# Final layer norm split across VectorE, GpSimd and ScalarE, with half-slot weight lows for the second MLP and an earlier, finer output store

A Trainium2 kernel in raw Bass, reviewed for correctness before it was run.

## The reference

~~~python
import math
import jax, jax.numpy as jnp
from jax import lax
import numpy as np
D_MODEL = 1024
BATCH = 1
SEQ = 512
DEPTH = 2
N_META = 16
N_EVEN = (DEPTH + 1) // 2
N_ODD = DEPTH // 2
S5_WIDTH = D_MODEL // 2
S5_GROUP = 16
S5_GROUPS = S5_WIDTH // S5_GROUP
S5_STATE = 64
S5_DT_MIN = 0.001
S5_DT_MAX = 0.1
SB_HEAD_DIM = 64
SB_WIDTH = D_MODEL // 2
SB_HEADS = SB_WIDTH // SB_HEAD_DIM
SB_BLOCK = 128
HG_WIDTH = D_MODEL
HG_DK = 128
HG_HEADS = HG_WIDTH // HG_DK
HG_DV = HG_WIDTH // HG_HEADS
HG_CHUNK = 64
D_FF = 4 * D_MODEL
IN_AB = S5_WIDTH + 3 * SB_WIDTH
IN_C = 4 * HG_WIDTH
ALPHA = (2.0 * DEPTH) ** 0.25
BETA = (8.0 * DEPTH) ** -0.25
LN_EPS = 1e-5
RMS_EPS = 1e-6
kernel_name = 'hybrid_s5_stickbreak_hgrn2_deepnorm_meta'
def layer_norm(x, g, b):
    xf = x.astype(jnp.float32)
    mu = jnp.mean(xf, axis=-1, keepdims=True)
    var = jnp.mean(jnp.square(xf - mu), axis=-1, keepdims=True)
    return (xf - mu) * lax.rsqrt(var + LN_EPS) * g + b
def s5_mixer(u, lam_re, lam_im, log_dt, b_re, b_im, c_re, c_im, d, w_glu, b_glu):
    bn, seq_len, _ = u.shape
    f32 = jnp.float32
    uf = u.astype(f32).reshape(bn, seq_len, S5_GROUPS, S5_GROUP)
    lam = lax.complex(lam_re.astype(f32), lam_im.astype(f32))
    dt = jnp.exp(log_dt.astype(f32))[:, None]
    lam_bar = jnp.exp(lam * dt)
    b_mat = lax.complex(b_re.astype(f32), b_im.astype(f32))
    b_bar = ((lam_bar - 1.0) / lam)[:, :, None] * b_mat
    bu = jnp.einsum('blgh,gph->blgp', uf.astype(jnp.complex64), b_bar)
    a = jnp.broadcast_to(lam_bar, (1, seq_len) + lam_bar.shape)
    def combine(left, right):
        a_l, s_l = left
        a_r, s_r = right
        return a_r * a_l, a_r * s_l + s_r
    _, states = lax.associative_scan(combine, (a, bu), axis=1)
    c_mat = lax.complex(c_re.astype(f32), c_im.astype(f32))
    y = jnp.real(jnp.einsum('blgp,ghp->blgh', states, c_mat)) + d.astype(f32) * uf
    y = jax.nn.gelu(y.reshape(bn, seq_len, S5_WIDTH))
    return y * jax.nn.sigmoid(y @ w_glu + b_glu)
def _stick_breaking_block(qb, kb, vb, start):
    z = jnp.einsum('bhqd,bhkd->bhqk', qb, kb)
    nq = qb.shape[2]
    nk = kb.shape[2]
    visible = jnp.arange(nk)[None, :] < (start + jnp.arange(nq))[:, None]
    log_keep = jnp.where(visible, jax.nn.log_sigmoid(-z), 0.0)
    later = lax.cumsum(log_keep, axis=3, reverse=True) - log_keep
    w = jnp.where(visible, jnp.exp(jax.nn.log_sigmoid(z) + later), 0.0)
    return jnp.einsum('bhqk,bhkd->bhqd', w, vb)
def stick_breaking_attention(q, k, v):
    bn, seq_len = q.shape[0], q.shape[1]
    f32 = jnp.float32
    q = q.astype(f32).transpose(0, 2, 1, 3) * (SB_HEAD_DIM ** -0.5)
    k = k.astype(f32).transpose(0, 2, 1, 3)
    v = v.astype(f32).transpose(0, 2, 1, 3)
    blocks = [(0, N_META)] + [(N_META + i * SB_BLOCK, SB_BLOCK)
                              for i in range((seq_len - N_META) // SB_BLOCK)]
    outs = [_stick_breaking_block(q[:, :, s:s + n], k[:, :, :s + n], v[:, :, :s + n], s)
            for s, n in blocks]
    o = jnp.concatenate(outs, axis=2)
    return o.transpose(0, 2, 1, 3).reshape(bn, seq_len, SB_HEADS * SB_HEAD_DIM)
def hgrn_lower_bound(gamma, layer):
    p = jax.nn.softmax(gamma.astype(jnp.float32), axis=0)
    return (jnp.cumsum(p, axis=0) - p[0])[layer]
def _to_chunks(t, n_chunks):
    bn, _, nh, dd = t.shape
    return t.reshape(bn, n_chunks, HG_CHUNK, nh, dd).transpose(1, 0, 3, 2, 4)
def hgrn2_mixer(q, f_pre, i_in, g, lb, norm_g):
    bn, seq_len, _ = q.shape
    f32 = jnp.float32
    f = lb + (1.0 - lb) * jax.nn.sigmoid(f_pre.astype(f32))
    log_f = jnp.log(f)
    k = 1.0 - f
    pad = HG_CHUNK - N_META
    n_chunks = (seq_len + pad) // HG_CHUNK
    def heads(t, dd):
        t = t.astype(f32).reshape(bn, seq_len, HG_HEADS, dd)
        return _to_chunks(jnp.pad(t, ((0, 0), (pad, 0), (0, 0), (0, 0))), n_chunks)
    qh, kh, vh, lh = heads(q, HG_DK), heads(k, HG_DK), heads(i_in, HG_DV), heads(log_f, HG_DK)
    causal = jnp.tril(jnp.ones((HG_CHUNK, HG_CHUNK), dtype=bool))
    def step(state, xs):
        qc, kc, vc, lc = xs
        b = jnp.cumsum(lc, axis=2)
        b_last = b[:, :, -1:, :]
        q_dec = qc * jnp.exp(b)
        scores = jnp.einsum('bhtd,bhsd->bhts', q_dec, kc * jnp.exp(-b))
        scores = jnp.where(causal, scores, 0.0)
        o = (jnp.einsum('bhts,bhse->bhte', scores, vc)
             + jnp.einsum('bhtd,bhde->bhte', q_dec, state))
        state = (jnp.exp(b_last[:, :, 0, :])[..., None] * state
                 + jnp.einsum('bhsd,bhse->bhde', kc * jnp.exp(b_last - b), vc))
        return state, o
    s0 = jnp.zeros((bn, HG_HEADS, HG_DK, HG_DV), f32)
    _, o = lax.scan(step, s0, (qh, kh, vh, lh))
    o = o.transpose(1, 0, 3, 2, 4).reshape(bn, seq_len + pad, HG_HEADS, HG_DV)[:, pad:]
    o = o * lax.rsqrt(jnp.mean(jnp.square(o), axis=-1, keepdims=True) + RMS_EPS)
    o = o * norm_g.astype(f32).reshape(HG_HEADS, HG_DV)
    return o.reshape(bn, seq_len, HG_WIDTH) * jax.nn.silu(g.astype(f32))
def setup_inputs(seed: int = 0) -> dict:
    key = jax.random.key(seed)
    ks = jax.random.split(key, 32)
    f32 = jnp.float32
    nrm = lambda k, shape, scale: jax.random.normal(k, shape, f32) * scale
    n_arange = jnp.pi * jnp.arange(S5_STATE, dtype=f32)
    return {
        'x': nrm(ks[0], (BATCH, SEQ, D_MODEL), 1.0),
        'meta': nrm(ks[1], (N_META, D_MODEL), 1.0),
        'w_in_ab': nrm(ks[2], (N_EVEN, D_MODEL, IN_AB), D_MODEL ** -0.5),
        's5_lam_re': -0.5 * jnp.exp(nrm(ks[3], (N_EVEN, S5_GROUPS, S5_STATE), 0.05)),
        's5_lam_im': n_arange + nrm(ks[4], (N_EVEN, S5_GROUPS, S5_STATE), 0.01),
        's5_log_dt': jax.random.uniform(ks[5], (N_EVEN, S5_GROUPS), f32,
                                        minval=math.log(S5_DT_MIN), maxval=math.log(S5_DT_MAX)),
        's5_b_re': nrm(ks[6], (N_EVEN, S5_GROUPS, S5_STATE, S5_GROUP), (2.0 * S5_GROUP) ** -0.5),
        's5_b_im': nrm(ks[7], (N_EVEN, S5_GROUPS, S5_STATE, S5_GROUP), (2.0 * S5_GROUP) ** -0.5),
        's5_c_re': nrm(ks[8], (N_EVEN, S5_GROUPS, S5_GROUP, S5_STATE), S5_STATE ** -0.5),
        's5_c_im': nrm(ks[9], (N_EVEN, S5_GROUPS, S5_GROUP, S5_STATE), S5_STATE ** -0.5),
        's5_d': nrm(ks[10], (N_EVEN, S5_GROUPS, S5_GROUP), 1.0),
        's5_w_glu': nrm(ks[11], (N_EVEN, S5_WIDTH, S5_WIDTH), S5_WIDTH ** -0.5),
        's5_b_glu': nrm(ks[12], (N_EVEN, S5_WIDTH), 0.01),
        'w_out_ab': nrm(ks[13], (N_EVEN, S5_WIDTH + SB_WIDTH, D_MODEL), BETA * (S5_WIDTH + SB_WIDTH) ** -0.5),
        'w_in_c': nrm(ks[14], (N_ODD, D_MODEL, IN_C), D_MODEL ** -0.5),
        'hgrn_gamma': nrm(ks[15], (DEPTH, HG_WIDTH), 0.1),
        'hgrn_norm_g': 1.0 + nrm(ks[16], (N_ODD, HG_WIDTH), 0.01),
        'w_out_c': nrm(ks[17], (N_ODD, HG_WIDTH, D_MODEL), BETA * HG_WIDTH ** -0.5),
        'ln_mix_g': 1.0 + nrm(ks[18], (DEPTH, D_MODEL), 0.01),
        'ln_mix_b': nrm(ks[19], (DEPTH, D_MODEL), 0.01),
        'mlp_w_up': nrm(ks[20], (DEPTH, D_MODEL, D_FF), D_MODEL ** -0.5),
        'mlp_b_up': nrm(ks[21], (DEPTH, D_FF), 0.01),
        'mlp_w_down': nrm(ks[22], (DEPTH, D_FF, D_MODEL), BETA * D_FF ** -0.5),
        'mlp_b_down': nrm(ks[23], (DEPTH, D_MODEL), 0.01),
        'ln_mlp_g': 1.0 + nrm(ks[24], (DEPTH, D_MODEL), 0.01),
        'ln_mlp_b': nrm(ks[25], (DEPTH, D_MODEL), 0.01),
    }
def reference(x, meta, w_in_ab, s5_lam_re, s5_lam_im, s5_log_dt, s5_b_re, s5_b_im, s5_c_re, s5_c_im,
              s5_d, s5_w_glu, s5_b_glu, w_out_ab, w_in_c, hgrn_gamma, hgrn_norm_g, w_out_c,
              ln_mix_g, ln_mix_b, mlp_w_up, mlp_b_up, mlp_w_down, mlp_b_down, ln_mlp_g, ln_mlp_b):
    bn = x.shape[0]
    h = jnp.concatenate([jnp.broadcast_to(meta.astype(x.dtype)[None], (bn, N_META, D_MODEL)), x], axis=1)
    seq_len = h.shape[1]
    for layer in range(DEPTH):
        if layer % 2 == 0:
            e = layer // 2
            proj = h @ w_in_ab[e]
            u = proj[..., :S5_WIDTH]
            qkv = proj[..., S5_WIDTH:].reshape(bn, seq_len, 3, SB_HEADS, SB_HEAD_DIM)
            a_out = s5_mixer(u, s5_lam_re[e], s5_lam_im[e], s5_log_dt[e], s5_b_re[e], s5_b_im[e],
                             s5_c_re[e], s5_c_im[e], s5_d[e], s5_w_glu[e], s5_b_glu[e])
            b_out = stick_breaking_attention(qkv[:, :, 0], qkv[:, :, 1], qkv[:, :, 2])
            mix = jnp.concatenate([a_out, b_out], axis=-1) @ w_out_ab[e]
        else:
            o_idx = layer // 2
            proj = h @ w_in_c[o_idx]
            q, f_pre, i_in, g = jnp.split(proj, 4, axis=-1)
            lb = hgrn_lower_bound(hgrn_gamma, layer)
            mix = hgrn2_mixer(q, f_pre, i_in, g, lb, hgrn_norm_g[o_idx]) @ w_out_c[o_idx]
        h = layer_norm(ALPHA * h + mix, ln_mix_g[layer], ln_mix_b[layer])
        hid = jnp.square(jax.nn.relu(h @ mlp_w_up[layer] + mlp_b_up[layer]))
        h = layer_norm(ALPHA * h + hid @ mlp_w_down[layer] + mlp_b_down[layer],
                       ln_mlp_g[layer], ln_mlp_b[layer])
    return h[:, N_META:, :]
_drawn_inputs = setup_inputs
def setup_inputs(seed=0):
    import zlib
    import numpy as np
    out = dict(_drawn_inputs(seed))
    spreads = {}
    factors = {'meta': 3.853,
     's5_lam_re': 64.0,
     's5_lam_im': 49.28,
     's5_log_dt': 51.136,
     's5_b_re': 64.0,
     's5_b_im': 64.0,
     's5_c_re': 64.0,
     's5_c_im': 64.0,
     's5_b_glu': 59.334,
     'hgrn_gamma': 3.03,
     'hgrn_norm_g': 46.612,
     'ln_mix_g': 3.787,
     'ln_mix_b': 3.706,
     'mlp_b_up': 7.979,
     'mlp_b_down': 22.504,
     'ln_mlp_g': 3.774,
     'ln_mlp_b': 3.601}
    for name, (base, spread) in spreads.items():
        noise = np.random.default_rng([zlib.crc32(name.encode()), seed]).standard_normal(out[name].shape)
        drawn = base * np.exp(spread * noise) if base else spread * noise
        out[name] = __import__('jax').numpy.asarray(drawn.astype(out[name].dtype))
    for name, factor in factors.items():
        out[name] = (out[name] * factor).astype(out[name].dtype)
    return out
~~~

## The kernel before

This version passed the check below.

Parts that the change does not touch are left out, as marked.

~~~python
from contextlib import ExitStack
import concourse.bass as bass
from concourse import mybir
ALU = mybir.AluOpType
ACT = mybir.ActivationFunctionType
F32 = mybir.dt.float32
F32R = mybir.dt.float32r
I32 = mybir.dt.int32
P = 128
D = 1024
KC = D // P
SEQ, NMETA = 512, 16
L = SEQ + NMETA
LH = L // 2
LPAD = 640
LEAD = 112
ALPHA = 4.0 ** 0.25
LN_EPS = 1e-5
RMS_EPS = 1e-6
SLOT = 2048
CH = 4
NCH = L // CH
NBLK = 5
NPAIR = 4
HGC = 9
GATE_MAX = 43.0
Z_MAX = 40.0
MAGIC = 12582912.0
TWO_PI = (6.28125, 0.0019350051879882812, 3.0199159819e-07)
INV_TWO_PI = 0.15915494309189535
RING = 3
STAGES = {}
# ... lines 33 to 45 left out
NSLOTS = _plan()
TOK = {"q0", "q1", "q2", "q3", "g", "out_c", *[f"{w}1{q}" for q in range(4) for w in ("up", "down")]}
IN_TMP = ["glu", "up00", "down00", "up10", "down10"]
LN_STAGE = ["out_ab", "down03", "out_c", "down13"]
QUADS = [f"up{layer}{q}" for layer in range(2) for q in range(1, 4)]
QUAD_SLOTS = [STAGES[name][0] + j for name in QUADS for j in range(4)]
QUAD_ORDER = [(0, 1), (0, 6), (0, 5), (0, 2), (0, 7),
# ... lines 53 to 55 left out
QUAD_BANKS = ((4, 5, 6), (7, 2, 3))
LOW_LN = {STAGES[name][0] + STAGES[name][1] + 2: n for n, name in enumerate(LN_STAGE[:3])}
HALF_OUT = {0: 0, 2: 4}
PIECES = {(0, 7): (0,), (1, 1): (1,), (1, 4): (2,), (1, 7): (3,)}
AFTER = {0: [("up00", 0), ("up00", 1), ("up00", 2), ("up00", 3)],
         1: [("f0", 0), ("f0", 1), ("q0", 0), ("q0", 1)],
         2: [("up10", 0), ("up10", 1), ("up10", 2), ("up10", 3)]}
AHEAD = {"up00": 2, "f0": 1, "q0": 1, "up10": 2}
# ... lines 64 to 76 left out
EMPTIED = _emptied()
FREE = 1
X = 4
T0 = (1, 3)
ZB = (4, 5, 6, 7, 0, 1)
GLU = STAGES["glu"][0]
RANK = {GLU: GLU + 1, GLU + 1: GLU}
G = STAGES["g"][0]
LOWS_DMA = [3, 4, 5]
LOWS_DVE = [1, 2, 6, 7, GLU + 1, GLU, *[STAGES[f"down0{q}"][0] + j for q in range(4) for j in range(2)],
            *range(G + 2, G + 6), *[STAGES[f"down1{q}"][0] + j for q in range(4) for j in range(2)]]
LOWS_POOL = [c for c in range(NSLOTS) if c and c not in LOWS_DVE and c not in LOWS_DMA and c not in QUAD_SLOTS]
FIRST_QUARTER = STAGES["up10"][0] + 3
QUARTER_LOWS = range(STAGES["q1"][0], G + 2)
V16 = [STAGES[f"i{p}"][0] for p in range(1, NPAIR)]
def products_before(k, m):
    done = [o for o in QUAD_ORDER if o[1] != 3]
    return len(done) * (k // 4) + done.index((k % 4, m)) + 1
def rank(c):
    return RANK.get(c, c)
def o_bank(i):
    return 2 + i % 2
def y_used(q):
    return 2 * (q + 1) + FREE
NROWS = 13
BIG = 1.0e30
UNIT_A = 432
UNIT = (UNIT_A, 400, 512)
NUNIT = 6 * NPAIR
GATES = {5: (0, 0), 7: (0, 1), 9: (1, 0), 11: (1, 1), 13: (2, 0), 15: (2, 1), 17: (3, 0), 19: (3, 1)}
GLU_HIGH = [4, 12, 16, 20]
GLU_LOW = [9, 14, 18, 22]
# ... lines 109 to 121 left out
def trunk(nc, x, meta, w_in_ab, s5_lam_re, s5_lam_im, s5_log_dt, s5_b_re, s5_b_im, s5_c_re, s5_c_im,
          s5_d, s5_w_glu, s5_b_glu, w_out_ab, w_in_c, hgrn_gamma, hgrn_norm_g, w_out_c,
          ln_mix_g, ln_mix_b, mlp_w_up, mlp_b_up, mlp_w_down, mlp_b_down, ln_mlp_g, ln_mlp_b, out):
    with ExitStack() as ctx:
        def sb(name, shape, dt=F32, where=ctx):
            return where.enter_context(nc.sbuf_tensor(name, shape, dt))
        def sem(name):
            return ctx.enter_context(nc.semaphore(name))
# ... lines 130 to 269 left out
        pb = ctx.enter_context(nc.psum_tensor("pb", [P, 8, 512], F32))
# ... lines 271 to 283 left out
        def width(name):
            return (L - start(name)) // 2
        def part(name, ap, a):
            z_ = start(name) + a * width(name)
            return ap[:, z_:z_ + width(name)]
# ... lines 289 to 308 left out
        def ln_bank(name, b):
            return pb[:, b:b + 2, 0:width(name)]
        def ln_part(name, b, a):
            return pb[:, b + a, 0:width(name)]
        rows_in = sem("rows_in")
# ... lines 314 to 329 left out
        tmp_free = sem("tmp_free")
        consts = sem("consts")
        att_consts = sem("att_consts")
        act_self = sem("act_self")
        dve_self = sem("dve_self")
        xt_done = sem("xt_done")
        xt_res = sem("xt_res")
        ready = sem("ready")
        xt_hi = sem("xt_hi")
        mix_hi = sem("mix_hi")
        mix_ready = sem("mix_ready")
        mix_last = sem("mix_last")
        out_half = sem("out_half")
        hid_ready = sem("hid_ready")
        summed = sem("summed")
        d_summed = sem("d_summed")
        sq_added = sem("sq_added")
        half_done = sem("half_done")
        half_tile = sem("half_tile")
        half_out = sem("half_out")
        ln_s1 = sem("ln_s1")
        ln_s2 = sem("ln_s2")
        s1_squared = sem("s1_squared")
        var_out = sem("var_out")
        guessed = sem("guessed")
# ... lines 355 to 503 left out
        def _(sp_):
            def free(c):
                for name, (s0, slots, t0, tiles) in STAGES.items():
                    if s0 <= c < s0 + slots:
                        sp_.wait_ge(tile_done, t0 + tiles * (c - s0 + 1) // slots)
            def load(c, src, kcs=KC):
                if c >= RING:
                    free(c - RING)
                sp_.dma_start(raw[:, c % RING, :].rearrange("p (k n) -> p k n", k=kcs), src).then_inc(w_in[c % RING], 16)
            def stream(name, w, width=256, kcs=KC, col0=0, skip=0):
                s0, slots, _, _ = STAGES[name]
# ... lines 515 to 517 left out
            xv = x[0].rearrange("(t p) d -> p t d", p=P)
            sp_.dma_start(meta_tok[:, :], meta).then_inc(x_in, 16)
            sp_.dma_start(x_tok[:, :, 0:D // 2], xv[:, :, 0:D // 2]).then_inc(x_in, 16)
            load(0, w_in_ab[0].rearrange("(k p) n -> p k n", p=P)[:, :, 0:256])
            sp_.dma_start(x_tok[:, :, D // 2:D], xv[:, :, D // 2:D]).then_inc(x_in_2, 16)
            load(1, w_in_ab[0].rearrange("(k p) n -> p k n", p=P)[:, :, 256:512])
            load(2, w_in_ab[0].rearrange("(k p) n -> p k n", p=P)[:, :, 512:768])
            for ri, src in enumerate([s5_b_re, s5_b_im]):
                sp_.dma_start(bb[:, ri], src[0].rearrange("(a s) p h -> (s p) a h", s=2)).then_inc(bc_in, 16)
            for ri, src in enumerate([s5_c_re, s5_c_im]):
                for dup in range(2):
# ... lines 529 to 534 left out
            load(GLU + 2, ab[:, :, 256:512])
            sp_.wait_ge(y_done, 4)
            load(GLU, s5_w_glu[0].rearrange("(k p) n -> p k n", p=P), 4)
            stream("out_ab", w_out_ab[0], skip=2)
            def mlp(layer):
                for q in range(4):
                    stream(f"up{layer}{q}", mlp_w_up[layer], col0=1024 * q)
                    stream(f"down{layer}{q}", mlp_w_down[layer][1024 * q:1024 * (q + 1), :])
            mlp(0)
            for p in range(NPAIR):
                stream(f"f{p}", w_in_c[0], col0=D + 256 * p)
                stream(f"q{p}", w_in_c[0], col0=256 * p)
                stream(f"i{p}", w_in_c[0], col0=2 * D + 256 * p)
            stream("g", w_in_c[0], col0=3 * D)
            stream("out_c", w_out_c[0])
            mlp(1)
            ov = out[0].rearrange("(t p) d -> p t d", p=P)
            sp_.wait_ge(ot_copied_act, 4)
            sp_.dma_start(ov[:, 0:2, :], o_tok[:, 0:2, :]).then_inc(out_sem, 16)
            sp_.wait_ge(ot_copied_act, 5)
            sp_.wait_ge(ot_copied, 1)
            sp_.dma_start(ov[:, 2:4, 0:512], o_tok[:, 2:4, 0:512]).then_inc(out_sem, 16)
            sp_.wait_ge(ot_copied_act, 6)
            sp_.dma_start(ov[:, 2, 512:D], o_tok[:, 2, 512:D]).then_inc(out_sem, 16)
            sp_.wait_ge(ot_copied, 2)
            sp_.dma_start(ov[:, 3, 512:D], o_tok[:, 3, 512:D]).then_inc(out_sem, 16)
            sp_.wait_ge(out_sem, 16 * 4)
        @block.gpsimd
        def _(pool):
            def low(c):
                if c in LOWS_POOL:
                    if c != FIRST_QUARTER:
                        pool.wait_ge(w_hi, rank(c) + 1)
                    if c in V16:
                        pool.wait_ge(v16_done, V16.index(c) + 1)
                    cuts = (0, SLOT)
                    if c in QUARTER_LOWS:
                        cuts = (0, SLOT // 4, SLOT // 2, 3 * SLOT // 4, SLOT)
                    elif c == FIRST_QUARTER:
                        cuts = (0, SLOT // 4, SLOT)
                    for k, (a, b) in enumerate(zip(cuts, cuts[1:])):
                        if c == FIRST_QUARTER:
                            pool.wait_ge(*((hi_quarter, 1) if k == 0 else (w_hi, rank(c) + 1)))
                        pool.tensor_tensor(wl[:, c % RING, a:b], raw[:, c % RING, a:b], wh[:, c % RING, a:b].bitcast(F32),
                                           ALU.subtract).then_inc(w_lo, 4 // (len(cuts) - 1))
            def low_dma(c):
                pool.wait_ge(w_neg, LOWS_DMA.index(c) + 1)
                pool.dma_start(wl[:, c % RING, :].rearrange("p (k n) -> p k n", k=KC),
                               w_in_ab[0].rearrange("(k p) n -> p k n", p=P)[:, :, 256 * c:256 * (c + 1)], accum_op=ALU.add).then_inc(w_lo_dma[c % RING], 16)
# ... lines 584 to 587 left out
            def low_piece(c, k):
                pool.wait_ge(w_hi, c + 1)
                q = slice(k * SLOT // 4, (k + 1) * SLOT // 4)
                ins = pool.tensor_tensor(wl[:, c % RING, q], raw[:, c % RING, q], wh[:, c % RING, q].bitcast(F32), ALU.subtract)
# ... lines 592 to 595 left out
            def lows_ln(n):
# ... lines 597 to 599 left out
                def add(m):
                    pool.wait_ge(squared, 9 * n + m + 1)
                    pool.wait_ge(sq_added, 6 * n + m - 1)
                    pool.tensor_tensor(flat(name, sqs[:, :]), flat(name, sqs[:, :]), flat(name, squares(m)),
# ... lines 604 to 613 left out
                if n < 3:
                    for a in range(2):
                        for m in range(KC):
                            pool.wait_ge(ln_out, 16 * n + 8 * a + m + 1)
                            pool.wait_ge(ln_hi, 16 * n + 8 * a + m + 1)
                            pool.tensor_tensor(part(name, hl[:, m, :], a), part(name, h[:, m, :], a),
                                               part(name, hh[:, m, :].bitcast(F32), a), ALU.subtract).then_inc(ready, 1)
                            if (a, m) in PIECES:
                                for k in PIECES[a, m]:
# ... lines 623 to 690 left out
                for w in "fqi":
                    lows(f"{w}{p}")
            def out_low(i):
                pool.wait_ge(mix_hi, 4 + i + 1)
                pool.tensor_tensor(ml[:, i, 16:L], (bc, lf)[i % 2][:, 16:L], mh[:, i, 16:L].bitcast(F32),
                                   ALU.subtract).then_inc(mix_ready, 1)
            for i in range(6):
                out_low(i)
            lows_ln(2)
            for name in ["up10", "down10", "up11", "down11", "up12", "down12", "up13"]:
                lows(name)
            lows_ln(3)
        @block.tensor
        def _(pe):
            def arrived(c):
                if c in LOWS_DMA:
                    pe.wait_ge(w_lo_dma[c % RING], 16 * (LOWS_DMA.index(c) // RING + 1))
                elif c in LOWS_DVE:
                    pe.wait_ge(w_lo_dve, LOWS_DVE.index(c) + 1)
                else:
                    pe.wait_ge(w_lo, 4 * LOWS_POOL.index(c) + 4)
            def begun(c):
                if c == FIRST_QUARTER:
                    pe.wait_ge(w_lo, 4 * LOWS_POOL.index(c) + 2)
                elif c == G + 5:
                    pe.wait_ge(out_half, 1)
                else:
                    arrived(c)
            def products(name, t, c, w0, rh, rl, first, last, hi=True, lo=True):
                lh, ll = wh[:, c % RING, w0:w0 + P], wl[:, c % RING, w0:w0 + P]
                bank = 2 * ((STAGES[name][2] + t) % 2)
                if name in ("glu", "out_ab") and t < 2:
                    bank += 4
                if name == "out_c" and t in (1, 2):
                    bank += 1
                todo = [(lh, rh)] if hi else []
                todo += [(lh, rl)] if lo else []
                todo += [(ll, rh)] if hi else []
# ... lines 729 to 742 left out
            def run(name, rh, rl, ready_=None, order=None, cols_=256, kcs=KC, first=0, between=None, norm=None, free=None, quarters=False, tile=0):
                s0, slots, t0, tiles = STAGES[name]
                per = tiles // slots
                for j in range(first, slots):
                    if not (quarters and j == 0):
                        begun(s0 + j)
                    for k in range(per):
# ... lines 750 to 752 left out
                        if free and j == first and k == 0:
                            pe.wait_ge(*free)
                        elif t0 + t >= 2:
                            pe.wait_ge(*free_bank(name, t))
                        if norm is not None and t == KC - 1:
                            last_tile(name, norm, rh, rl, s0 + j, lambda kc: kc * cols_ + k * P, order or range(kcs))
                            continue
                        for n, kc in enumerate(order or range(kcs)):
                            if j == 0 and k == 0 and ready_:
                                pe.wait_ge(*ready_(n))
                            if quarters and t == 0 and n % 2 == 0:
                                pe.wait_ge(w_first, n // 2 + 1)
                            if k == 0 and n == {FIRST_QUARTER: 2, G + 5: 4}.get(s0 + j, KC):
                                arrived(s0 + j)
                            mm = products(name, t, s0 + j, kc * cols_ + k * P, rh[:, kc, :], rl[:, kc, :], n == 0, n == kcs - 1)
                            if between and n < kcs - 1:
                                between(t, n)
                            if norm is not None and t == 4 and n == kcs // 2:
                                guess_mean(name, norm)
                        mm.then_inc(tile_done, 1)
                        if between:
                            between(t, kcs - 1)
            def ones_half(name, b, a, w, src, first, last):
                return pe.matmul(pb[:, b + a, 0:width(name)], w[:, :], part(name, src, a), start=first, stop=last)
            def guess_mean(name, n):
                pe.wait_ge(guess_in, n + 1)
# ... lines 779 to 791 left out
            def last_square(name, n, a):
                pe.wait_ge(squared, 9 * n + 8 + a)
                ones_half(name, 4, a, mean_w, tmq[:, 1, :], False, True).then_inc(ln_s2, 1)
            def last_tile(name, n, rh, rl, c, w0, order):
# ... lines 796 to 809 left out
            def run_after(n):
                tiles = AFTER[n]
                s0 = STAGES[tiles[0][0]][0]
                def part_products(k, a, kc, lo):
# ... lines 814 to 820 left out
                    return pe.matmul(o, ll, xh, start=False, stop=False, skip_group_check=True)
                def done(mm, a):
                    mm.then_inc(tile_done if a else half_tile, 1)
                arrived(s0)
# ... lines 825 to 1042 left out
            V_MID = {6: [(kernels, 1)], 8: [(inputs, 3), (outputs, 1)], 9: [(kernels, 2)]}
            V_STEPS = {0: [(turn_b, 0)], 1: [(inputs, 0)], 2: [(turn_b, 1)], 3: [(inputs, 1), (kernels, 0)],
# ... lines 1045 to 1296 left out
            for a in range(2):
                for kc in range(KC):
                    pe.wait_ge(ln_out, 48 + 8 * a + kc + 1)
                    if a and kc == 4:
                        pe.wait_ge(ot_copied_act, 2)
                    for t in (2 * a, 2 * a + 1):
                        mm = turn(kc, t)
# ... lines 1304 to 1310 left out
        def _(act):
# ... lines 1312 to 1314 left out
            def high(c):
                if c == FIRST_QUARTER:
                    act.wait_ge(w_in[c % RING], 16 * (c // RING + 1))
                    for q, done in ((slice(0, SLOT // 4), hi_quarter), (slice(SLOT // 4, SLOT), w_hi)):
                        act.activation(wh[:, c % RING, q], raw[:, c % RING, q], ACT.Copy).then_inc(done, 1)
                elif c < NSLOTS:
                    act.wait_ge(w_in[c % RING], 16 * (c // RING + 1))
                    act.activation(wh[:, c % RING, :], raw[:, c % RING, :], ACT.Copy).then_inc(w_hi, 1)
                if c in LOWS_DMA:
                    act.wait_ge(w_hi, c + 1)
                    act.activation(wl[:, c % RING, :], raw[:, c % RING, :], ACT.Copy, scale=-1.0).then_inc(w_neg, 1)
            def quad_high(k, part_):
                c = QUAD_SLOTS[k]
# ... lines 1328 to 1332 left out
                if part_ == "a2":
                    act.wait_ge(s1_summed, k + 1)
                    act.activation(high_[:, :, P:256], wide[:, :, P:256], ACT.Copy).then_inc(w_hi, 1)
                if part_[0] == "s":
                    i = int(part_[1]) - 2
# ... lines 1338 to 1518 left out
            def glu_high(k):
                q = slice(k * SLOT // 4, (k + 1) * SLOT // 4)
                if k == 0:
                    act.wait_ge(w_in[GLU % RING], 16 * (GLU // RING + 1))
                act.activation(wh[:, GLU % RING, q], raw[:, GLU % RING, q], ACT.Copy).then_inc(glu_hi if k < 3 else w_hi, 1)
            def softplus_0():
                act.wait_ge(z0_ready, 2)
# ... lines 1526 to 1583 left out
            def run_ln(n):
# ... lines 1585 to 1591 left out
                def square(m):
                    act.wait_ge(centred, 13 * n + (m + 1 if m < 4 else m + 5))
                    if m >= 2:
                        act.wait_ge(sq_added, 6 * n + m - 2)
                    act.activation(flat(name, squares(m)), flat(name, h[:, m, :]), ACT.Square).then_inc(squared, 1)
                def last_square(a):
                    act.wait_ge(centred, 13 * n + 12 + a)
                    act.wait_ge(sq_added, 6 * n + 5)
                    act.activation(part(name, tmq[:, 1, :], a), part(name, h[:, 7, :], a), ACT.Square).then_inc(squared, 1)
                def square_of_mean(a):
                    act.wait_ge(ln_s1, 2 * n + 1 + a)
                    act.activation(part(name, total[:, :], a), ln_part(name, 6, a), ACT.Square).then_inc(s1_squared, 1)
                def guess(a):
                    guess_inv_sqrt(ln_part(name, 4, a), part(name, tmq[:, 0, :], a), var_out, 2 * n + 1 + a)
                for t in range(KC - 1):
                    if t == 4:
                        act.wait_ge(summed, n + 1)
                        act.activation(flat(name, tmq_r[:, 0, :]), flat(name, total[:, :]), ACT.Copy).then_inc(guess_in, 1)
                        for m in range(4):
                            square(m)
                    if t >= 4:
                        square(t)
                    if (t + 1) % per == 0:
                        high(s0 + t // per + 2)
                high(s0 + slots + 1)
                def hi(m, a):
                    act.wait_ge(scaled, 16 * n + 8 * a + m + 1)
                    _, b = gain_shift(n, m)
                    act.activation(part(name, hh[:, m, :], a), part(name, h[:, m, :], a), ACT.Identity,
                                   bias=b).then_inc(ln_hi, 1)
                def shifted(m, a):
# ... lines 1623 to 1629 left out
                for a in range(2):
                    for m in range(KC):
                        if n < 3:
                            hi(m, a)
                        else:
                            shifted(m, a)
                        if n < 3 and m >= 1:
                            shifted(m - 1, a)
                        if n < 3 and m == KC - 1:
                            shifted(m, a)
                        if a == 0 and m == 1:
                            last_square(1)
                        if a == 0 and m == 2:
                            square_of_mean(1)
                        if a == 0 and m == 5:
                            guess(1)
                        if a == 0 and m == 7 and n < 3:
                            high(s0 + slots + 2)
                        if a and n in (0, 2) and m in (2, 3):
                            first_halves(2 * m - 4, ((1, 3), (0, 2))[m - 2])
                        if n == 3 and a == 0 and m == 7:
                            for k in range(4):
                                copy_out(k % 2, k // 2)
                if n == 3:
                    for g in range(2):
                        copy_out(2, g)
            def copy_out(t, g):
                act.wait_ge(ot_done, {(0, 0): 1, (1, 0): 2, (0, 1): 3, (1, 1): 4, (2, 0): 5, (2, 1): 7}[t, g])
                act.activation(o_tok[:, t, 512 * g:512 * (g + 1)], pb[:, out_bank(t, g), :], ACT.Copy).then_inc(ot_copied_act, 1)
            run_ln(0)
            def down(layer, q):
                name = f"down{layer}{q}"
                s0, _, t0, tiles = STAGES[name]
                k = 4 * QUADS.index(f"up{layer}{q + 1}")
                empty = into_tmp(name, ACT.Identity, lambda t: cols_b[:, 32 + 8 * layer + t:32 + 8 * layer + t + 1]) if q == 0 else None
                for t in range(tiles):
# ... lines 1666 to 1812 left out
            def take_g(n):
                act.wait_ge(tile_done, STAGES["g"][2] + n + 1)
                if n >= 2:
                    act.wait_ge(g_prod, n - 1)
                act.activation(tmp[:, n % 2, 16:L], dense("g", n), ACT.Copy).then_inc(emptied_by["act"], 1)
            def g_softplus(n):
                e = tmq[:, n % 2, 16:L]
# ... lines 1820 to 1852 left out
        def _(dve):
            me = Chain(dve, dve_self)
            lo = Chain(dve, low_self)
            TT, TS, STT = dve.tensor_tensor, dve.tensor_scalar, dve.scalar_tensor_tensor
# ... lines 1857 to 1861 left out
            def first_low(k):
                dve.wait_ge(w_hi, 1)
                q = slice(k * SLOT // 4, (k + 1) * SLOT // 4)
                TT(wl[:, 0, q], raw[:, 0, q], wh[:, 0, q].bitcast(F32), ALU.subtract).then_inc(w_first, 1)
            for kc in range(KC + 1):
                if kc < KC:
# ... lines 1868 to 1888 left out
            def low_piece(c, k, of):
                q = slice(k * SLOT // of, (k + 1) * SLOT // of)
                if c == GLU and k < 3:
                    dve.wait_ge(glu_hi, k + 1)
                elif k == 0 or c == GLU:
                    dve.wait_ge(w_hi, rank(c) + 1)
                ins = TT(wl[:, c % RING, q], raw[:, c % RING, q], wh[:, c % RING, q].bitcast(F32), ALU.subtract)
                if k < of - 1:
                    lo.step(ins)
                else:
                    lo.settle()
                    ins.then_inc(w_lo_dve, 1)
            def low(c):
                low_piece(c, 0, 1)
            def T(k):
                return pt[:, k, :]
            def step(ins):
                me.step(ins)
                me.settle()
            lr, li = cols_b[:, 0:16], cols_b[:, 16:32]
            dve.wait_ge(par_dve, 1)
            g0, g1 = cols_b[:, 56:64], cols_b[:, 64:72]
            step(TT(lbp[:, 0, :], g0, g1, ALU.max))
            step(TT(lbp[:, 1, :], g0, lbp[:, 0, :], ALU.subtract))
            step(TT(lbp[:, 2, :], g1, lbp[:, 0, :], ALU.subtract))
            dve.wait_ge(par_act, 1)
            TT(T(1), lr, T(0), ALU.mult).then_inc(par_dve, 1)
# ... lines 1916 to 1951 left out
            PR, PI = (lambda k: pw[:, 0, :, k]), (lambda k: pw[:, 1, :, k])
# ... lines 1953 to 1982 left out
            step(TT(bb[:, 1], u3, u4, ALU.add))
            def powers_times(o, k1, srcr, srci, neg, done, between=None):
                t = carve(scratch, 0, [16, k1, 16])
                pr, pi = (pw[:, k, :, 0:k1].unsqueeze(3).broadcast_to([P, 16, k1, 16]) for k in range(2))
# ... lines 1987 to 1994 left out
                if neg:
                    line1 = o[:, 1].rearrange("p a b c -> p (a b c)")
                    STT(line1, line1, -1.0, t.rearrange("p a b c -> p (a b c)"), ALU.mult, ALU.subtract).then_inc(done, 1)
                else:
                    TT(o[:, 1], o[:, 1], t, ALU.add).then_inc(done, 1)
                dve.wait_ge(done, 1)
            for g, ps in enumerate(halves_of):
                me.step(dve.memset(group[ps, g:g + 1], 1.0))
# ... lines 2003 to 2137 left out
            for m in range(6):
# ... lines 2139 to 2142 left out
                if 1 <= m < 5:
                    n = m - 1
                    dve.wait_ge(gate_ready, n + 1)
                    TT(by_token(uqk[:, n, :]), by_token(uqk[:, n, :]), in_chunks(tmp[:, (t0 + n) % 2, :]), ALU.mult).then_inc(glu_out, 1)
                    dve.wait_ge(glu_out, n + 1)
                    dve.sem_inc(tmp_free, 1)
# ... lines 2149 to 2173 left out
            def quad_low(k, part_):
# ... lines 2175 to 2182 left out
                if part_ == "a2":
                    dve.wait_ge(w_hi, rank(c) + 1)
                    dve.wait_ge(s_summed[0], k + 1)
                    TT(low_[:, :, P:256], wide[:, :, P:256], high_[:, :, P:256].bitcast(F32), ALU.subtract).then_inc(a2_lo, 1)
# ... lines 2187 to 2207 left out
            def residual(layer, q):
# ... lines 2209 to 2211 left out
                for t in range(tiles):
                    if q == 0:
                        hm = flat(name, h[:, t, :])
                        wait_tile(name, t)
                        STT(hm, hm, ALPHA, flat(name, tmp[:, (t0 + t) % 2, :]), ALU.mult, ALU.add).then_inc(tmp_free, 1)
                    else:
                        hc = cols(name, h[:, t, :])
# ... lines 2219 to 2236 left out
            def run_quads(name):
# ... lines 2238 to 2241 left out
                def u2(j):
# ... lines 2243 to 2245 left out
                    dve.wait_ge(hid_ready, 8 * (4 * int(name[2]) + int(name[3])) + 2 * (j - 1))
                    TT(part(name, y_rows(k, 0), 1), pb[:, QUAD_BANKS[j % 2][1], 0:w], m1_home(k, w), ALU.add).then_inc(u2_out, 1)
                def u3(j):
                    k = k0 + j
                    dve.wait_ge(product, products_before(k, 7))
                    TT(part(name, y_rows(k, 1), 1), pb[:, QUAD_BANKS[j % 2][1], 0:w], m1_home(k, w), ALU.add).then_inc(u3_out, 1)
                def c22(j):
                    k = k0 + j
# ... lines 2254 to 2257 left out
                def c21(j):
                    k = k0 + j
                    dve.wait_ge(product, products_before(k, 4))
                    TT(part(name, y_rows(k, 1), 0), pb[:, QUAD_BANKS[j % 2][1], 0:w], m1_home(k, w), ALU.add).then_inc(c21_out, 1)
                def c12(j):
                    k = k0 + j
# ... lines 2264 to 2311 left out
            def layer_norm(n, scale):
# ... lines 2313 to 2355 left out
                def variance(a):
                    dve.wait_ge(s1_squared, 2 * n + 1 + a)
                    dve.wait_ge(ln_s2, 2 * n + 1 + a)
                    STT(ln_part(name, 4, a), ln_part(name, 4, a), LN_EPS, part(name, total[:, :], a), ALU.add,
                        ALU.subtract).then_inc(var_out, 1)
                def settle_mean(m, a):
                    hp = part(name, h[:, m, :], a)
                    me.step(TT(hp, hp, ln_part(name, 6, a), ALU.subtract))
                def root(a):
                    inv_sqrt_banked(part(name, tmq[:, 0, :], a), ln_part(name, 4, a), 2 * n + 1 + a + (8 if n >= 2 else 0))
                def scale_(m, a):
                    me.settle()
                    g, _ = gain_shift(n, m)
                    hp = part(name, h[:, m, :], a)
                    STT(hp, hp, g, ln_part(name, 4, a), ALU.mult, ALU.mult).then_inc(scaled, 1)
                last_add(0)
                dve.wait_ge(squared, 9 * n + 7)
                dve.wait_ge(s1_squared, 2 * n + 1)
                for m in range(2):
                    settle_mean(m, 0)
                variance(0)
                settle_mean(2, 0)
                settle_mean(3, 0)
                root(0)
                for m in range(KC):
                    scale_(m, 0)
                    if m == 0:
                        last_add(1)
                    if m < 4:
                        settle_mean(m + 4, 0)
                    if m == 4:
                        variance(1)
                    if m >= 5:
                        settle_mean(m - 5, 1)
                settle_mean(3, 1)
                root(1)
                for m in range(KC):
                    scale_(m, 1)
                    if m < 4:
                        settle_mean(m + 4, 1)
            def hidden(name):
                t0 = STAGES[name][2]
                freed = 2 + tmp_before(name)
                for t in range(8):
                    if t == 4:
                        x_sums(name)
                    if t == 6:
                        low(STAGES[name][0] + 4)
                    par = (t0 + t) % 2
                    a = flat(name, tmq[:, par, :])
                    r = flat(name, rel[:, t, :] if name[-1] == "0" and t < 4 else tmp[:, par, :])
                    wait_tile(name, t)
                    me.step(TT(a, r, r, ALU.mult))
                    high_, low_ = (flat(name, part_[int(name[2])][:, t, :]) for part_ in (hidh, hidl))
                    TT(high_, r, r, ALU.mult).then_inc(tmp_free, 1)
                    me.settle()
                    dve.wait_ge(tmp_free, freed + t + 1)
                    TT(low_, a, high_.bitcast(F32), ALU.subtract).then_inc(hid_ready, 1)
            def mlp(layer):
                hidden(f"up{layer}0")
                low(STAGES[f"up{layer}0"][0] + 5)
                for q in range(3):
                    residual(layer, q)
# ... lines 2419 to 2432 left out
            def clamp(n):
                dve.wait_ge(tile_done, STAGES[f"f{n // 2}"][2] + n % 2 + 1)
                if n < 2:
# ... lines 2436 to 2440 left out
                    return
                TS(halves(tmp[:, n % 2, :]), dense(f"f{n // 2}", n % 2), -GATE_MAX, None, ALU.max).then_inc(emptied_by["dve"], 1)
            def f_scan(n):
                e = tmp[:, n % 2, :]
# ... lines 2445 to 2447 left out
            def f_keys(n):
                dve.wait_ge(f_exp, n * 2 + 2)
                me.settle()
                if n == 1:
                    step(dve.tensor_copy(elast[:, n, :], qd[:, n, 15:L:64]))
                    q_decayed(n)
                TT(kd[:, n, :], tmp[:, n % 2, :], tmq[:, n % 2, :], ALU.mult).then_inc(f_kd, 1)
                if n != 1:
                    step(dve.tensor_copy(elast[:, n, :], qd[:, n, 15:L:64]))
# ... lines 2457 to 2490 left out
            def g_clamp(n):
                dve.wait_ge(*emptied("g", n))
                TS(tmq[:, n % 2, 16:L], tmp[:, n % 2, 16:L], -GATE_MAX, None, ALU.max).then_inc(g_clamped, 1)
            def gate(n):
                e = tmq[:, n % 2, 16:L]
                dve.wait_ge(g_gate, n + 1)
                TT(e, e, tmp[:, n % 2, 16:L], ALU.mult).then_inc(g_prod, 1)
                dve.wait_ge(g_prod, n + 1)
                dve.wait_ge(normed, n + 1)
                if n >= 2:
                    dve.wait_ge(mix_ready, 4 + n - 1)
                STT((bc, lf)[n % 2][:, 16:L], on[:, n, 16:L], cols_b[:, 72 + n:73 + n], e, ALU.mult, ALU.mult).then_inc(ho, 1)
            def low_half(k):
                c, q = G + 5, slice(k * SLOT // 2, (k + 1) * SLOT // 2)
                dve.wait_ge(w_hi, rank(c) + 1)
                TT(wl[:, c % RING, q], raw[:, c % RING, q], wh[:, c % RING, q].bitcast(F32),
                   ALU.subtract).then_inc(w_lo_dve if k else out_half, 1)
            def out_low(i):
                dve.wait_ge(mix_hi, 4 + i + 1)
                TT(ml[:, i, 16:L], (bc, lf)[i % 2][:, 16:L], mh[:, i, 16:L].bitcast(F32), ALU.subtract).then_inc(mix_last, 1)
            clamp(0)
            clamp(1)
            for n in range(2):
                f_scan(n)
                f_keys(n)
                if n == 0:
                    q_decayed(n)
            dve.wait_ge(consts, 6)
            for p in range(1, NPAIR):
# ... lines 2520 to 2538 left out
            for n in range(8):
# ... lines 2540 to 2551 left out
                if n < 7:
                    g_clamp(n + 1)
                gate(n)
                if n == 1:
                    finish(6)
                if n == 3:
                    low(G + 3)
                if n == 4:
                    finish(7)
                    low(G + 4)
                if n == 7:
                    out_low(7)
                    low_half(0)
                    low_half(1)
            layer_norm(2, ALPHA)
            mlp(1)
            for g in range(2):
                dve.wait_ge(ot_done, 6 + 2 * g)
                dve.tensor_copy(o_tok[:, 3, 512 * g:512 * (g + 1)], pb[:, out_bank(3, g), :]).then_inc(ot_copied, 1)
_INS = ['x', 'meta', 'w_in_ab', 's5_lam_re', 's5_lam_im', 's5_log_dt', 's5_b_re', 's5_b_im', 's5_c_re', 's5_c_im',
        's5_d', 's5_w_glu', 's5_b_glu', 'w_out_ab', 'w_in_c', 'hgrn_gamma', 'hgrn_norm_g', 'w_out_c',
        'ln_mix_g', 'ln_mix_b', 'mlp_w_up', 'mlp_b_up', 'mlp_w_down', 'mlp_b_down', 'ln_mlp_g', 'ln_mlp_b']
def kernel(**inputs):
    import numpy as _np
    import concourse.bacc as _bacc
    from concourse import mybir as _mybir
# ... lines 2578 to 2580 left out
    for name in _INS:
        a = _np.ascontiguousarray(inputs[name])
        arrays[f"in_{name}"] = a
        args.append(nc.dram_tensor(f"in_{name}", a.shape, _mybir.dt.from_np(a.dtype), kind="ExternalInput").ap())
    args.append(nc.dram_tensor("out_h", (1, SEQ, D), F32, kind="ExternalOutput").ap())
# ... lines 2586 to 2589 left out
~~~

## The change

The change shortens the tail of the kernel. In the last layer norm, ScalarE copies the second half's mean into SBUF so that GpSimd can subtract it from rows 4 to 7 while VectorE handles rows 0 to 3. Output copies for the first two token tiles are interleaved with the second half's shifts, and the first store leaves after two copies instead of four. The half-slot low scheme used for `G + 5` is generalised to the first slot of `down10`, so TensorE can start on its first four contraction chunks sooner.

~~~diff
--- before.py
+++ after.py
@@ -86,8 +86,9 @@
 LOWS_DVE = [1, 2, 6, 7, GLU + 1, GLU, *[STAGES[f"down0{q}"][0] + j for q in range(4) for j in range(2)],
             *range(G + 2, G + 6), *[STAGES[f"down1{q}"][0] + j for q in range(4) for j in range(2)]]
 LOWS_POOL = [c for c in range(NSLOTS) if c and c not in LOWS_DVE and c not in LOWS_DMA and c not in QUAD_SLOTS]
 FIRST_QUARTER = STAGES["up10"][0] + 3
+HALF_LOWS = [G + 5, STAGES["down10"][0]]
 QUARTER_LOWS = range(STAGES["q1"][0], G + 2)
 V16 = [STAGES[f"i{p}"][0] for p in range(1, NPAIR)]
 def products_before(k, m):
     done = [o for o in QUAD_ORDER if o[1] != 3]
@@ -338,9 +339,11 @@
         xt_hi = sem("xt_hi")
         mix_hi = sem("mix_hi")
         mix_ready = sem("mix_ready")
         mix_last = sem("mix_last")
-        out_half = sem("out_half")
+        low_half_done = sem("low_half_done")
+        mean_copied = sem("mean_copied")
+        pool_settled = sem("pool_settled")
         hid_ready = sem("hid_ready")
         summed = sem("summed")
         d_summed = sem("d_summed")
         sq_added = sem("sq_added")
@@ -548,18 +551,20 @@
             stream("g", w_in_c[0], col0=3 * D)
             stream("out_c", w_out_c[0])
             mlp(1)
             ov = out[0].rearrange("(t p) d -> p t d", p=P)
+            sp_.wait_ge(ot_copied_act, 2)
+            sp_.dma_start(ov[:, 0:2, 0:512], o_tok[:, 0:2, 0:512]).then_inc(out_sem, 16)
             sp_.wait_ge(ot_copied_act, 4)
-            sp_.dma_start(ov[:, 0:2, :], o_tok[:, 0:2, :]).then_inc(out_sem, 16)
+            sp_.dma_start(ov[:, 0:2, 512:D], o_tok[:, 0:2, 512:D]).then_inc(out_sem, 16)
             sp_.wait_ge(ot_copied_act, 5)
             sp_.wait_ge(ot_copied, 1)
             sp_.dma_start(ov[:, 2:4, 0:512], o_tok[:, 2:4, 0:512]).then_inc(out_sem, 16)
             sp_.wait_ge(ot_copied_act, 6)
             sp_.dma_start(ov[:, 2, 512:D], o_tok[:, 2, 512:D]).then_inc(out_sem, 16)
             sp_.wait_ge(ot_copied, 2)
             sp_.dma_start(ov[:, 3, 512:D], o_tok[:, 3, 512:D]).then_inc(out_sem, 16)
-            sp_.wait_ge(out_sem, 16 * 4)
+            sp_.wait_ge(out_sem, 16 * 5)
         @block.gpsimd
         def _(pool):
             def low(c):
                 if c in LOWS_POOL:
@@ -699,8 +704,13 @@
             lows_ln(2)
             for name in ["up10", "down10", "up11", "down11", "up12", "down12", "up13"]:
                 lows(name)
             lows_ln(3)
+            pool.wait_ge(mean_copied, 1)
+            pool.wait_ge(squared, 36)
+            for m in range(4, KC):
+                hp = part("down13", h[:, m, :], 1)
+                pool.tensor_tensor(hp, hp, part("down13", tmp[:, 0, :], 1), ALU.subtract).then_inc(pool_settled, 1)
         @block.tensor
         def _(pe):
             def arrived(c):
                 if c in LOWS_DMA:
@@ -711,10 +721,10 @@
                     pe.wait_ge(w_lo, 4 * LOWS_POOL.index(c) + 4)
             def begun(c):
                 if c == FIRST_QUARTER:
                     pe.wait_ge(w_lo, 4 * LOWS_POOL.index(c) + 2)
-                elif c == G + 5:
-                    pe.wait_ge(out_half, 1)
+                elif c in HALF_LOWS:
+                    pe.wait_ge(low_half_done, HALF_LOWS.index(c) + 1)
                 else:
                     arrived(c)
             def products(name, t, c, w0, rh, rl, first, last, hi=True, lo=True):
                 lh, ll = wh[:, c % RING, w0:w0 + P], wl[:, c % RING, w0:w0 + P]
@@ -761,9 +771,9 @@
                             if j == 0 and k == 0 and ready_:
                                 pe.wait_ge(*ready_(n))
                             if quarters and t == 0 and n % 2 == 0:
                                 pe.wait_ge(w_first, n // 2 + 1)
-                            if k == 0 and n == {FIRST_QUARTER: 2, G + 5: 4}.get(s0 + j, KC):
+                            if k == 0 and n == (2 if s0 + j == FIRST_QUARTER else 4 if s0 + j in HALF_LOWS else KC):
                                 arrived(s0 + j)
                             mm = products(name, t, s0 + j, kc * cols_ + k * P, rh[:, kc, :], rl[:, kc, :], n == 0, n == kcs - 1)
                             if between and n < kcs - 1:
                                 between(t, n)
@@ -1600,8 +1610,10 @@
                     act.activation(part(name, tmq[:, 1, :], a), part(name, h[:, 7, :], a), ACT.Square).then_inc(squared, 1)
                 def square_of_mean(a):
                     act.wait_ge(ln_s1, 2 * n + 1 + a)
                     act.activation(part(name, total[:, :], a), ln_part(name, 6, a), ACT.Square).then_inc(s1_squared, 1)
+                    if n == 3 and a:
+                        act.activation(part(name, tmp[:, 0, :], a), ln_part(name, 6, a), ACT.Copy).then_inc(mean_copied, 1)
                 def guess(a):
                     guess_inv_sqrt(ln_part(name, 4, a), part(name, tmq[:, 0, :], a), var_out, 2 * n + 1 + a)
                 for t in range(KC - 1):
                     if t == 4:
@@ -1640,17 +1652,19 @@
                         if a == 0 and m == 1:
                             last_square(1)
                         if a == 0 and m == 2:
                             square_of_mean(1)
-                        if a == 0 and m == 5:
+                        if a == 0 and m == (4 if n == 3 else 5):
                             guess(1)
                         if a == 0 and m == 7 and n < 3:
                             high(s0 + slots + 2)
                         if a and n in (0, 2) and m in (2, 3):
                             first_halves(2 * m - 4, ((1, 3), (0, 2))[m - 2])
                         if n == 3 and a == 0 and m == 7:
-                            for k in range(4):
-                                copy_out(k % 2, k // 2)
+                            copy_out(0, 0)
+                            copy_out(1, 0)
+                        if n == 3 and a and m in (2, 4):
+                            copy_out(m // 2 - 1, 1)
                 if n == 3:
                     for g in range(2):
                         copy_out(2, g)
             def copy_out(t, g):
@@ -1899,8 +1913,13 @@
                     lo.settle()
                     ins.then_inc(w_lo_dve, 1)
             def low(c):
                 low_piece(c, 0, 1)
+            def low_halves(c):
+                dve.wait_ge(w_hi, rank(c) + 1)
+                for k, done in ((0, low_half_done), (1, w_lo_dve)):
+                    q = slice(k * SLOT // 2, (k + 1) * SLOT // 2)
+                    TT(wl[:, c % RING, q], raw[:, c % RING, q], wh[:, c % RING, q].bitcast(F32), ALU.subtract).then_inc(done, 1)
             def T(k):
                 return pt[:, k, :]
             def step(ins):
                 me.step(ins)
@@ -2384,24 +2403,29 @@
                     if m < 4:
                         settle_mean(m + 4, 0)
                     if m == 4:
                         variance(1)
-                    if m >= 5:
+                    if 5 <= m < (7 if n == 3 else 8):
                         settle_mean(m - 5, 1)
-                settle_mean(3, 1)
+                if n < 3:
+                    settle_mean(3, 1)
                 root(1)
                 for m in range(KC):
+                    if n == 3 and m >= 4:
+                        dve.wait_ge(pool_settled, m - 3)
                     scale_(m, 1)
-                    if m < 4:
+                    if n == 3 and m < 2:
+                        settle_mean(m + 2, 1)
+                    if n < 3 and m < 4:
                         settle_mean(m + 4, 1)
             def hidden(name):
                 t0 = STAGES[name][2]
                 freed = 2 + tmp_before(name)
                 for t in range(8):
                     if t == 4:
                         x_sums(name)
                     if t == 6:
-                        low(STAGES[name][0] + 4)
+                        (low_halves if name == "up10" else low)(STAGES[name][0] + 4)
                     par = (t0 + t) % 2
                     a = flat(name, tmq[:, par, :])
                     r = flat(name, rel[:, t, :] if name[-1] == "0" and t < 4 else tmp[:, par, :])
                     wait_tile(name, t)
@@ -2499,13 +2523,8 @@
                 dve.wait_ge(normed, n + 1)
                 if n >= 2:
                     dve.wait_ge(mix_ready, 4 + n - 1)
                 STT((bc, lf)[n % 2][:, 16:L], on[:, n, 16:L], cols_b[:, 72 + n:73 + n], e, ALU.mult, ALU.mult).then_inc(ho, 1)
-            def low_half(k):
-                c, q = G + 5, slice(k * SLOT // 2, (k + 1) * SLOT // 2)
-                dve.wait_ge(w_hi, rank(c) + 1)
-                TT(wl[:, c % RING, q], raw[:, c % RING, q], wh[:, c % RING, q].bitcast(F32),
-                   ALU.subtract).then_inc(w_lo_dve if k else out_half, 1)
             def out_low(i):
                 dve.wait_ge(mix_hi, 4 + i + 1)
                 TT(ml[:, i, 16:L], (bc, lf)[i % 2][:, 16:L], mh[:, i, 16:L].bitcast(F32), ALU.subtract).then_inc(mix_last, 1)
             clamp(0)
@@ -2560,10 +2579,9 @@
                     finish(7)
                     low(G + 4)
                 if n == 7:
                     out_low(7)
-                    low_half(0)
-                    low_half(1)
+                    low_halves(G + 5)
             layer_norm(2, ALPHA)
             mlp(1)
             for g in range(2):
                 dve.wait_ge(ot_done, 6 + 2 * g)
~~~

## The check

The check is the build for the chip, then a run in the instruction-level simulator with its race detector on. The run must end, and the outputs must be finite and agree with the reference within bounds. The ways it can end:

A. it passes
B. a data race: two accesses to the same memory (SBUF, PSUM or DRAM) that nothing orders, a PSUM bank conflict among them
C. a semaphore race: a wait that different increments can meet, or an increment or clear that is not ordered with a wait and can change what the wait sees
D. deadlock or hang: instructions wait on each other for ever, whether the build finds the cycle, the simulator stops, or the run times out
E. NaN or inf turns up in an output or on the way
F. wrong values: finite, but they differ from the reference by more than the check allows
G. a read of memory that was never written or still holds another tile's data, or an access out of bounds
H. the build refuses the kernel: no space, an operand or instruction that the hardware rules do not allow, or a check of the builder such as low-precision accumulation
I. the chip stops the program with an error

## The review, before the run

**Mean copy and bank 7 (least trusted).** `ln_part(name, 6, a)` with a = 1 is PSUM bank 7.
- ScalarE now reads it twice: the Square that increments `s1_squared`, then the new `ACT.Copy` that increments `mean_copied`.
- VectorE reads the same bank in `settle_mean(0, 1)` and `settle_mean(1, 1)`, at m = 5 and 6 of the first scale loop.
- VectorE's last relevant wait is in `variance(1)`: `dve.wait_ge(s1_squared, 2 * n + 1 + a)`, value 8. The Square meets it, before the copy has run. Nothing on VectorE waits for `mean_copied`.
- `root(1)` is ordered after the copy through `guess(1)`, but it comes after those two subtractions.

So a ScalarE read and a VectorE read of bank 7, on the same partitions, have no ordering edge. The Trainium skill's PSUM page counts read against read from two engines in one bank and quadrant as a collision.

The old code kept these reads apart. Even the first half waits for `s1_squared` before `settle_mean(0, 0)`, although `ln_s1` would be enough for the data.

In time the gap is probably safe. The copy takes about (172 + 256)/1.2 ≈ 360 ns. VectorE has `variance(1)` and `scale_(5, 0)` in between, about 400 ns each. A detector that looks only at overlap, or only at pairs with a write, would stay silent. One that asks for an ordering per bank would report it.

**GpSimd subtraction: safe.**
- `squared` gains 9 per norm (seven full squares and two halves), so 36 means every square of n = 3 has read `h`.
- `mean_copied` follows `ln_s1` = 8, so the mean matmul is also finished.
- Each subtraction increments `pool_settled`. `scale_(m, 1)` waits for m − 3, which is 1 to 4 for m = 4 to 7.
- VectorE settles rows 0 and 1 in the first loop and rows 2 and 3 during m = 0 and 1 of the second. `me.settle()` in `scale_` covers them. No row is missed or subtracted twice.
- All operands are in SBUF, so GpSimd touches no PSUM.

**`tmp[:, 0, :]`.** Its visible late users, `up10` and `down10`, finish long before the last norm. The fp32 copy keeps the mean exact.

**`guess(1)` at m = 4: no cycle.** It waits for `var_out`. That needs `scale_(4, 0)`, `s1_squared` = 8 and `ln_s2` = 8, all produced by instructions already issued.

**Output copies.** ScalarE order is still (0,0), (1,0), (0,1), (1,1), (2,0), (2,1).
- The SP waits of 2, 4, 5 and 6 match the regions stored.
- Five DMAs give 80, matching `16 * 5`.
- TensorE's `ot_copied_act` ≥ 2 at kc = 4 is still met before the second half begins.
- `out_bank` is not shown. That wait implies that only the banks of (0,0) and (1,0) are reused, so the later (0,1) and (1,1) copies should not collide.
- The `ot_done` waits of 3 and 4 need only first-half transposes, so ScalarE cannot deadlock there.

**Half lows: safe.**
- `low_halves` runs for `G + 5` and then `down10`, so `low_half_done` reaches 1 and then 2, as `HALF_LOWS.index(c) + 1` expects.
- The second half increments `w_lo_dve` once, so later counts do not move.
- A slot holds 8 chunks of 256 columns, so 1024 elements are chunks 0 to 3. `arrived` comes at n = 4. This relies on `down10` running in natural chunk order, which fits how `hidden` produces its tiles.
- The ring slot is free because `w_hi` follows `w_in`, which follows `free(c - RING)`.

**Build.** One semaphore is renamed and two are added. No new SBUF or PSUM is allocated.

Chances: A 41%, B 49%, C 2%, D 2%, E 1%, F 2%, G 1%, H 1%, I 1%.

Forecast: B

## The result

The version failed with a data race.

~~~text
PsumBankConflict: PSUM bank conflict (core 0): DVE READ(pb) and the earlier Activation READ(pb) both use PSUM bank 7, partitions 0-31, and nothing orders them: the earlier instruction is Activation instruction #971 and engine DVE is only synchronized with Activation instructions through #970. Two engines may not access one 2048-byte PSUM bank within the same 32-partition quadrant at the same time, reads included and whether or not their bytes overlap (here partitions 0-127 on Activation and 0-127 on DVE): the bank is one single-ported RAM per partition and the hardware does not arbitrate. On trn2 the NEFF runs to completion and NRT reports TRAINIUM_NC_ERROR_TYPE_PSUM_COLLISION (NRT_EXEC_COMPLETED_WITH_ERR, code 1004), a colliding read can return corrupted data and a colliding Activation or DVE write is mostly dropped; measured for every pairing of a PE write, an Activation read or write and a DVE read or write in one block, clean across quadrants and across banks. Order the two with a semaphore wait, or put them on different banks. (neuron-cc's scheduler fences such pairs, in a pass concourse does not run; Tile serializes the accesses to each PSUM bank.)
Prior Instruction I-12668 : ACT Activation out=[dt.float32@tmp_set+272:[[1056, 128], [1, 256]]] in=[dt.float32@pb_set+3584:[[4096, 128], [1, 256]], 0, 1, 0] func=ActivationFunctionType.Copy  update:S[mean_copied]++1
Current Instruction I-15609 : DVE TensorTensor out=[dt.float32@h_set+272:[[4224, 128], [1, 256]]] in=[dt.float32@h_set+272:[[4224, 128], [1, 256]], dt.float32@pb_set+3584:[[4096, 128], [1, 256]]] op=AluOpType.subtract  update:S[dve_self]++1
~~~

## The repair

A later version passed the same check. Against the failing version:

~~~diff
--- before.py
+++ after.py
@@ -2398,18 +2398,20 @@
                 root(0)
                 for m in range(KC):
                     scale_(m, 0)
                     if m == 0:
                         last_add(1)
                     if m < 4:
                         settle_mean(m + 4, 0)
                     if m == 4:
                         variance(1)
+                    if n == 3 and m == 5:
+                        dve.wait_ge(mean_copied, 1)
                     if 5 <= m < (7 if n == 3 else 8):
                         settle_mean(m - 5, 1)
                 if n < 3:
                     settle_mean(3, 1)
                 root(1)
                 for m in range(KC):
                     if n == 3 and m >= 4:
                         dve.wait_ge(pool_settled, m - 3)
                     scale_(m, 1)
~~~

## Why

The fault is a missing ordering edge on PSUM bank 7. The change gave ScalarE a second read of that bank, and VectorE's existing wait covers only the first.

The ScalarE side is `square_of_mean(1)` in the last norm, n = 3. It first squares `ln_part(name, 6, a)` and increments `s1_squared`. The added line then reads the same operand again: `act.activation(part(name, tmp[:, 0, :], a), ln_part(name, 6, a), ACT.Copy).then_inc(mean_copied, 1)`. With a = 1 the operand is `pb[:, 7, 0:width(name)]`.

The VectorE side is the first scale loop. At m = 4 it calls `variance(1)`, whose first wait is `dve.wait_ge(s1_squared, 2 * n + 1 + a)`, that is 8. At m = 5 it calls `settle_mean(0, 1)`, which subtracts `ln_part(name, 6, a)`: bank 7 again. The Square alone raises `s1_squared` to 8, so that wait proves the Square done and says nothing of the Copy behind it.

The tool message matches piece by piece:
- `pb_set+3584` is 7 × 512, the start of bank 7.
- The earlier instruction writes `tmp_set+272` and updates `mean_copied`, so it is the new Copy.
- The later one writes `h_set+272` with 256 columns. A row of `h` has 528 columns, and 272 + 256 = 528, so this is row 0, second half: `settle_mean(0, 1)`.
- VectorE is synchronised with Activation instructions through #970, and the Copy is #971. In the code, the Square comes directly before the Copy, so #970 is very likely the Square. The message does not name it.

Both accesses to `pb` are reads, so no stale value is at stake. The checker objects because two engines may be in one bank and quadrant at once. The older version had no such pair here, because the Square was the only ScalarE read of bank 7 in `square_of_mean(1)` and `s1_squared` covered it.

The repair adds `dve.wait_ge(mean_copied, 1)` under `if n == 3 and m == 5`, directly before `settle_mean(0, 1)`. `mean_copied` is incremented when the Copy completes, so the read at m = 5 now follows it. So do the later reads: `settle_mean(1, 1)` at m = 6 and rows 2 and 3 in the second loop, since VectorE issues them after the wait. This orders the two engines and does not merely hide the report.

The wait cannot close a cycle. The Copy sits behind the a = 0, m = 2 step on ScalarE, which VectorE has already supplied by its own m = 5. GpSimd also waits for `mean_copied` at 1, and a second waiter on that value does no harm.

The repair consists of those two lines only. The GpSimd subtractions, `pool_settled`, the half lows, `guess(1)` at m = 4, the interleaved output copies and the five stores are unchanged in the version that passed. Apart from the GpSimd subtractions, for which the Copy was added, none of them bears on this fault.

The evidence does not settle whether the two reads ever overlapped in simulated time. The message says only that nothing orders them.

## On a chip

It could do harm: the Trainium skill's PSUM page reports that a ScalarE read and a VectorE read overlapping in one bank and quadrant raised the collision error on every execute measured and mostly returned wrong data. The VectorE page's cycle table puts the Copy at about (172 + 256)/1.2 ≈ 360 ns, with two VectorE instructions of about 390 ns each between the wait and the subtraction, so an actual overlap looks unlikely though nothing forbids it. No chip run is shown.

## The review in hindsight

The review named both instructions, the bank and the missing edge, and chose the right letter. The deciding step was "The Square meets it, before the copy has run. Nothing on VectorE waits for `mean_copied`." It asked exactly which increment satisfies VectorE's wait and saw that the new read is issued after that increment. It also checked that `root(1)`, which is ordered behind the Copy, comes too late to protect the reads at m = 5 and m = 6. The tool reported the first of those two subtractions.

Its remaining doubt was whether the checker works from ordering or from overlap in time, and whether it counts two reads, which kept A at 41%. The code held a hint that it named itself: the first half already waits for `s1_squared` before `settle_mean(0, 0)`, although the data would need only `ln_s1`. A kernel that passes this check while paying for a wait between two reads suggests that such pairs matter. The time estimate bears on the harm on a chip, not on whether the pair is ordered.

## What to carry to other kernels

When an engine gains an extra PSUM read behind one that already signals, check every wait on the old semaphore: it covers nothing that the engine issues after the instruction that carries the increment. Pair up reads as well as writes, by bank and 32-partition quadrant, for each two engines among TensorE, ScalarE and VectorE. A comfortable time gap between the two is not an ordering; look for a wait that cannot be met before the last reader has completed.
